# A change to a kernel

A Trainium2 kernel in Tile. Each change is traced through the code before it is run; then its result is given, and at the end why.

## The inputs

From the reference program:

~~~python
D_MODEL = 1024
BATCH = 1
SEQ = 256
DEPTH = 2
GRID_W = 64
CTX_LEN = 256
A_WIDTH = 512
A_GROUPS = 4
A_GROUP_DIM = A_WIDTH // A_GROUPS
A_CHUNK = 128
B_HEADS = 4
B_HEAD_DIM = 64
B_QK = B_HEADS * 2 * B_HEAD_DIM
B_V = B_HEADS * 2 * B_HEAD_DIM
Q_BLOCK = 128
ROPE_BASE = 10000.0
C_HEADS = 4
C_HEAD_DIM = 128
C_WIDTH = C_HEADS * C_HEAD_DIM
C_CONV = 3
GDN_CHUNK = 64
N_BRANCHES = 3
D_FF = 2816
FFN_CONV = 3
EPS = 1e-6
IN_SPLITS = (A_WIDTH, A_WIDTH, B_QK, B_QK, B_V, C_WIDTH, C_WIDTH, C_WIDTH, C_WIDTH,
             2 * C_HEADS, 2 * C_HEADS, N_BRANCHES * D_MODEL)
D_IN = sum(IN_SPLITS)
kernel_name = 'hybrid_gated_branch_diffusion_block'
~~~

The reference program's inputs, by name, type and shape:

~~~text
x: float32 [1, 256, 1024]
c: float32 [1, 1024]
ctx: float32 [1, 256, 1024]
c_ctx: float32 [1024]
w_mod: float32 [2, 1024, 6144]
b_mod: float32 [2, 6144]
norm1_g: float32 [2, 1024]
w_in: float32 [2, 1024, 7696]
sgu_norm_g: float32 [2, 4, 128]
sgu_w: float32 [2, 4, 128, 128]
sgu_b: float32 [2, 4, 128]
w_a_br: float32 [2, 512, 1024]
q_norm_g: float32 [2, 64]
k_norm_g: float32 [2, 64]
lambda_q1: float32 [2, 64]
lambda_k1: float32 [2, 64]
lambda_q2: float32 [2, 64]
lambda_k2: float32 [2, 64]
subln_g: float32 [2, 128]
w_b_br: float32 [2, 512, 1024]
conv_qkv_w: float32 [2, 3, 1536]
a_log: float32 [2, 2, 4]
dt_bias: float32 [2, 2, 4]
gdn_norm_g: float32 [2, 128]
w_c_br: float32 [2, 512, 1024]
w_o: float32 [2, 1024, 1024]
norm2_g: float32 [2, 1024]
w_up: float32 [2, 1024, 5632]
conv_ffn_w: float32 [2, 3, 5632]
w_down: float32 [2, 2816, 1024]
~~~

## The kernel

This version passes the check below. Parts that the changes do not touch are left out, as marked.

~~~python
import itertools
import math
from contextlib import ExitStack
import numpy as np
import concourse.bass as bass
import concourse.tile as tile
from concourse import mybir
F32 = mybir.dt.float32
F32R = mybir.dt.float32r
BF16 = mybir.dt.bfloat16
I32 = mybir.dt.int32
AF = mybir.ActivationFunctionType
ALU = mybir.AluOpType
AX = mybir.AxisListType
PSUM = bass.MemoryType.PSUM
L = 2
D = 1024
NT = 512
SEQ = 256
DFF = 2816
EPS = 1e-6
NEG = -30000.0
AHEAD = 300000
NFQ = 6
PO = {}
_o = 0
for _n, _w in (("bmod", 48), ("n1g", 8), ("n2g", 8), ("cq", 36), ("cf", 132), ("sg", 4), ("sub", 1), ("gn", 1),
               ("alog", 8), ("dtb", 8), ("qg", 64), ("kg", 64)):
    PO[_n] = (_o, _o + _w)
    _o += _w
NP = _o
NPP = PO["cq"][0]
CO = {}
# ... lines 34 to 38 left out
NCST = _o
NFIRST = CO["tri0"][0]
NKEEP = CO["mE"][0]
def shape_constants():
    c = np.zeros((128, NCST), np.float32)
    def put(name, a):
        s, e = CO[name]
        c[:, s:e] = np.asarray(a, np.float32).reshape(128, e - s)
# ... lines 47 to 69 left out
    put("eye4", np.tile(np.eye(32), (4, 1)))
# ... lines 71 to 74 left out
    col = (t % 64).astype(np.float32)[:, None] * inv
    cs, sn = np.zeros((SEQ, 2, 2, nf), np.float32), np.zeros((SEQ, 2, 2, nf), np.float32)
    for i, a in enumerate((row, col)):
        cs[:, i, 0] = cs[:, i, 1] = np.cos(a)
        sn[:, i, 0], sn[:, i, 1] = -np.sin(a), np.sin(a)
    put("cos", cs.reshape(2, 128, 64).transpose(1, 0, 2))
    put("sin", sn.reshape(2, 128, 64).transpose(1, 0, 2))
    return c
def host_layout(i):
# ... lines 84 to 92 left out
    def fm(a):
        l, k, m = a.shape
        return a.reshape(l, k // 128, 128, m // 128, 128).transpose(0, 3, 2, 1, 4)
# ... lines 96 to 108 left out
    def put(name, a):
        s, e = PO[name]
        pr[:, :, s:e] = a
    def cols(a):
        return a.reshape(L, -1, 128).transpose(0, 2, 1)
    def rep(a):
        return np.broadcast_to(a.reshape(L, 1, -1), (L, 128, a.reshape(L, -1).shape[1]))
# ... lines 116 to 121 left out
    put("sg", i["sgu_norm_g"].transpose(0, 2, 1))
    put("sub", i["subln_g"][:, :, None])
    put("gn", i["gdn_norm_g"][:, :, None])
    for name, key in (("alog", "a_log"), ("dtb", "dt_bias")):
# ... lines 126 to 135 left out
def body(tc, a, out, dbg=None):
    nc = tc.nc
    es = ExitStack()
    with es:
        _Kernel(tc, a, out, es, dbg).run()
class _Kernel:
    def __init__(self, tc, a, out, es, dbg):
        self._gt = (None, None)
        self.tc, self.nc, self.a, self.out, self.dbg = tc, tc.nc, a, out, dbg or {}
        pool = lambda n, b, **k: es.enter_context(tc.tile_pool(name=n, bufs=b, **k))
        self.cp = pool("cp", 1)
        self.wp = pool("wp", 2)
        self.hp = pool("hp", 1)
        self.sp = pool("sp", 1)
        self.tp = pool("tp", 3)
        self.dp = pool("dp", 1, space=bass.MemoryType.DRAM)
        self.ps = pool("ps", 1, space=PSUM)
    def dump(self, name, ap):
        if name in self.dbg:
            self.nc.sync.dma_start(out=self.dbg[name], in_=ap)
    def slot(self, i, name, shape, dt=F32):
        return self.sp.tile(shape, dt, tag=f"S{i}", name=name)
    def tmp(self, name, shape, dt=F32, tag="t2", bufs=None):
        return self.tp.tile(shape, dt, tag=tag, name=name, **({} if bufs is None else {"bufs": bufs}))
    def small(self, name, shape, tag=None, bufs=1):
        return self.cp.tile(shape, F32, tag=tag or name, name=name, bufs=bufs)
    BANKS = {"p": 2, "g": 3, "a": 2, "b": 1}
    def bank(self, tag, name):
        return self.ps.tile([128, 512], F32, tag=tag, name=name, bufs=self.BANKS[tag])
    def C(self, name):
        s, e = CO[name]
        return self.cst0[:, s:e] if e <= NFIRST else self.cst[:, s - NFIRST:e - NFIRST]
    def P(self, l, name, j=None, n=1):
        s, e = PO[name]
        par = self.part[:, l, :] if e <= NPP else self.par[l]
        off = 0 if e <= NPP else NPP
        if j is None:
            return par[:, s - off:e - off]
        return par[:, s - off + j:s - off + j + n]
    def tt(self, out, a, b, op):
        self.nc.vector.tensor_tensor(out=out, in0=a, in1=b, op=op)
    def mul(self, out, a, b):
        self.tt(out, a, b, ALU.mult)
    def add(self, out, a, b):
        self.tt(out, a, b, ALU.add)
    def sub(self, out, a, b):
        self.tt(out, a, b, ALU.subtract)
    def ts(self, out, a, s1, s2, op0, op1):
        self.nc.vector.tensor_scalar(out=out, in0=a, scalar1=s1, scalar2=s2, op0=op0, op1=op1)
    def stt(self, out, a, s, b, op0, op1):
        self.nc.vector.scalar_tensor_tensor(out=out, in0=a, scalar=s, in1=b, op0=op0, op1=op1)
    def act(self, out, a, f, scale=1.0, bias=0.0, **k):
        self.nc.scalar.activation(out, a, f, bias=bias, scale=scale, **k)
    def mm(self, out, lhsT, rhs, start=True, stop=True, **k):
        self.nc.tensor.matmul(out, lhsT, rhs, start=start, stop=stop, **k)
    def rsqrt(self, out, src, scale, bias, chain):
        nc = self.nc
        shape = list(out.shape)
        v, t = (self.cp.tile(shape, F32, tag="rsq" + n + chain, name="rsq" + n, bufs=1) for n in "vt")
        if isinstance(bias, float):
            self.ts(v, src, scale, bias, ALU.mult, ALU.add)
        else:
            self.stt(v, src, scale, bias, ALU.mult, ALU.add)
        nc.vector.tensor_scalar(out=t.bitcast(I32), in0=v.bitcast(I32), scalar1=1, scalar2=None,
                                op0=ALU.arith_shift_right)
        self.ts(out.bitcast(I32), t.bitcast(I32), -1.0, float(0x5F3759DF), ALU.mult, ALU.add)
        for _ in range(3):
            self.mul(t, out, out)
            self.stt(t, t, -0.5, v, ALU.mult, ALU.mult)
            self.stt(out, t, 1.5, out, ALU.add, ALU.mult)
    def split(self, hi, lo, src):
        self.act(hi, src, AF.Copy)
        self.sub(lo, src, hi.bitcast(F32))
    def wload(self, src, n):
        r = self.wp.tile([128, n], F32, tag="wr", name="wr", bufs=3)
        self.nc.sync.dma_start(out=r, in_=src)
        return r
    def wblock(self, src, n, step):
        hi, lo = [], []
        r = self.wload(src, n)
        for s in range(0, n, step):
            m = min(step, n - s)
            h = self.wp.tile([128, m], F32R, tag="wh", name="wh", bufs=4)
            o = self.wp.tile([128, m], F32R, tag="wl", name="wl", bufs=4)
            self.split(h, o, r[:, s:s + m])
            hi.append(h)
            lo.append(o)
        return hi, lo
    def mm3(self, ps, wh, wl, xh, xl, first, last):
        self.mm(ps, wh, xh, start=first, stop=False)
        self.mm(ps, wl, xh, start=False, stop=False)
        self.mm(ps, wh, xl, start=False, stop=last)
    def proj_fm(self, src, kt, xh, xl, c0, ps):
        wh, wl = self.wblock(src, kt * 128, 512)
        for k in range(kt):
            i, s = k // 4, slice(k % 4 * 128, k % 4 * 128 + 128)
            self.mm3(ps[:, :NT - c0], wh[i][:, s], wl[i][:, s], xh[:, k, c0:], xl[:, k, c0:], k == 0, k == kt - 1)
    def first_w(self, srcs, i):
        w = []
        for src in srcs:
            wh, wl = self.wblock(src[:, 4 * i:4 * i + 4].rearrange("p k m -> p (k m)"), 512, 512)
            w.append((wh[0], wl[0]))
        return w
    def proj_first(self, srcs, xh, xl, c0, pss):
        n = NT - c0
        for i in range(2):
            next(self.rest, None)
            for j0 in range(0, len(srcs), 4):
                js = range(j0, min(j0 + 4, len(srcs)))
                if i == 0 and j0 > 0:
                    next(self.rest, None)
                w = self.ahead or self.first_w([srcs[j] for j in js], i)
                self.ahead = None
                order = [(k, j) for k in range(4) for j in js]
                if i == 1:
                    order.sort(key=lambda t: t[1])
                for k, j in order:
                    s = slice(128 * k, 128 * k + 128)
                    kk = 4 * i + k
                    wh, wl = w[j - j0]
                    self.mm3(pss[j][:, :n], wh[:, s], wl[:, s], xh[:, kk, c0:], xl[:, kk, c0:], kk == 0, kk == 7)
    def run(self):
        nc = self.nc
        self.ahead = None
        xf, N = self.start()
        xsrc = self.a["xT"]
        for l in range(L):
            last = l == L - 1
            if l > 0:
                self.load_par(l)
            hh, hl = self.norm_end(N)
            c0 = 256 if last else 0
            xf, N = self.mixer(l, hh, hl, xsrc, c0)
            hh, hl = self.norm_end(N)
            N = self.ffn(l, hh, hl, xf, c0, self.mod(1, range(4), (9, 10)) if not last else iter(()))
            if not last:
                xsrc = self.dp.tile([128, 8, NT], F32, tag="xs", name="xs")
                for j in range(2):
                    nc.scalar.dma_start(out=xsrc[:, 4 * j:4 * j + 4], in_=xf.t[j])
        for j in range(2):
            nc.sync.dma_start(out=self.out[:, 4 * j:4 * j + 4], in_=xf.t[j][:, :, 256:512])
    def load_par(self, l, eng=None):
        self.par[l] = self.cp.tile([128, NP - NPP], F32, tag="par", name="par")
        (eng or self.nc.scalar).dma_start(out=self.par[l], in_=self.a["par"][:, l, NPP:])
    def start(self):
        nc = self.nc
        cT = self.cp.tile([128, 8, 2], F32, tag="cT", name="cT")
        nc.sync.dma_start(out=cT, in_=self.a["cT"])
        self.cst0 = self.cp.tile([128, NFIRST], F32, tag="cst0", name="cst0")
        nc.sync.dma_start(out=self.cst0, in_=self.a["cst"][:, :NFIRST])
        self.part = self.cp.tile([128, L, NPP], F32, tag="part", name="part")
        nc.sync.dma_start(out=self.part, in_=self.a["par"][:, :, :NPP])
        xf = self.load_x(self.a["xT"], nc.sync)
        self.par = {}
        self.sc = self.cp.tile([128, 8, 32], F32, tag="scond", name="scond")
        nc.vector.memset(self.sc, 0.0)
        self.act(self.sc[:, :, 0:2], cT, AF.Silu)
        self.modv = [self.small(f"modv{l}", [128, 48, 2]) for l in range(L)]
        self.nlam = {}
        order = [(g, kb) for g in (2, 0, 3, 1) for kb in range(2)]
        wm = {}
        for (g, kb), i in zip(order, (1, 2, 3, 6, 7, 8, 9, 10)):
            if g == 3 and kb == 0:
                self.ahead = self.first_w([self.a["wfm"][0, j] for j in range(4)], 0)
            wm[g, kb] = self.mod_load(0, g, kb, i)
        mods = itertools.islice(self.mod(0, (2, 0, 3, 1), (0,), "g", wm), 3, None, 4)
        N = self.norm_begin(0, 0, xf, 0, mods=mods)
        for k in range(8):
            self.norm_add(N, k)
        return xf, N
    def load_rest(self):
        nc = self.nc
        self.load_par(0, nc.sync)
        self.cst = self.cp.tile([128, NKEEP - NFIRST], F32, tag="cst", name="cst")
        nc.sync.dma_start(out=self.cst, in_=self.a["cst"][:, NFIRST:NKEEP])
        mk = self.tmp("mk", [128, 256])
        nc.sync.dma_start(out=mk, in_=self.a["cst"][:, NKEEP:])
        self.identb = self.cp.tile([128, 128], BF16, tag="identb", name="identb")
        nc.vector.tensor_copy(self.identb, self.C("ident"))
        self.maskb = self.cp.tile([128, 2, 128], BF16, tag="maskb", name="maskb")
        nc.vector.tensor_copy(self.maskb.rearrange("p a b -> p (a b)"), mk)
    def load_x(self, src, eng=None):
        t = [self.slot(4 + j, f"xf{j}", [128, 4, NT]) for j in range(2)]
        for j in range(2):
            (eng or self.nc.scalar).dma_start(out=t[j], in_=src[:, 4 * j:4 * j + 4])
        return _Two(t)
    def lam(self, l):
        nc = self.nc
        lt = self.tmp("lamt", [128, 256])
        nc.scalar.dma_start(out=lt, in_=self.a["lam"][l])
        v = lt.rearrange("p (a b d) -> p a b d", a=2, b=2)
        pr = self.tmp("lamp", [128, 2, 64])
        s = self.small("lams", [128, 2])
        self.mul(pr, v[:, :, 0], v[:, :, 1])
        nc.vector.tensor_reduce(out=s, in_=pr, axis=AX.X, op=ALU.add)
        self.act(s, s, AF.Exp)
        li = 0.8 - 0.6 * math.exp(-0.3 * l)
        t = self.nlam[l] = self.small("nlam", [128, 1])
        self.sub(t, s[:, 1:2], s[:, 0:1])
        nc.vector.tensor_scalar_add(t, t, -li)
    def mod_load(self, l, g, kb, slot):
        r = self.slot(slot, "wm", [128, 4, 512])
        self.nc.sync.dma_start(out=r, in_=self.a["wmod"][l, g, kb])
        return r
    def mod(self, l, groups, slots, tag="a", loaded=None):
        at = itertools.cycle(slots)
        for g in groups:
            pm = None
            for kb in range(2):
                r = self.mod_load(l, g, kb, next(at)) if loaded is None else loaded[g, kb]
                if pm is None:
                    pm = self.bank(tag, "pmod")
                for q in range(4):
                    self.mm(pm[32 * q:32 * q + 32, :], self.sc[:, 4 * kb + q, :], r[:, q, :], start=kb == 0, stop=kb == 1)
                if kb == 0:
                    yield
            m4 = self.tmp("m4", [128, 512])
            self.nc.vector.transpose(m4, pm)
            mv = m4.rearrange("p (j b r) -> p b j r", b=4, r=32)
            pc = self.bank("b", "pmc")
            for b in range(4):
                self.mm(pc[32 * b:32 * b + 32, 0:8], self.C("eye4"), mv[:, b, :, 0:2], tile_position=(0, 32 * b))
            self.add(self.modv[l][:, 4 * g:4 * g + 4, :], pc[:, 0:8].rearrange("p (j v) -> p j v", v=2),
                     self.P(l, "bmod", 4 * g, 4).unsqueeze(2).to_broadcast([128, 4, 2]))
            yield
    def norm_begin(self, l, n, xf, c0, slots=(), mods=None):
        N = dict(l=l, n=n, xf=xf, c0=c0, mods=mods, s=24 * n)
        N["xn"] = _Two([self.slot(i, "xn", [128, 4, NT]) for i in slots]) if slots else xf
        N["a1"] = self.small(f"a1_{l}{n}", [128, 8, 2])
        N["hh"] = self.hp.tile([128, 8, NT], F32R, tag="hh", name="hh")
        N["hl"] = self.hp.tile([128, 8, NT], F32R, tag="hl", name="hl")
        N["sum"] = self.tmp("sqs", [128, NT - c0], tag="go", bufs=4)
        if mods is None:
            self.norm_gain(N, 0, 8)
        return N
    def norm_gain(self, N, k0, k1):
        g = self.P(N["l"], "n2g" if N["n"] else "n1g", k0, k1 - k0).unsqueeze(2).to_broadcast([128, k1 - k0, 2])
        self.stt(N["a1"][:, k0:k1], self.modv[N["l"]][:, N["s"] + 8 + k0:N["s"] + 8 + k1, :], 1.0, g, ALU.add, ALU.mult)
    @staticmethod
    def halves(c0):
        return [(v, slice(256 * v, 256 * v + 256)) for v in range(c0 // 256, 2)]
    def norm_add(self, N, k):
        x, c0 = N["xf"], N["c0"]
        if k == 0:
            self.act(N["sum"], x[:, k, c0:], AF.Square)
        else:
            sq = self.tmp("sq", [128, NT - c0])
            self.act(sq, x[:, k, c0:], AF.Square)
            self.add(N["sum"], N["sum"], sq)
        if N["mods"] is None:
            for v, cs in self.halves(c0):
                self.nc.vector.tensor_scalar_mul(N["xn"][:, k, cs], x[:, k, cs], N["a1"][:, k, v:v + 1])
    def norm_end(self, N):
        c0, mods, hh, hl, xn, a1, s = (N[i] for i in ("c0", "mods", "hh", "hl", "xn", "a1", "s"))
        mv = self.modv[N["l"]]
        nt = (NT - c0) // 128
        halves = self.halves(c0)
        pss = self.bank("b", "pss")
        for t in range(nt):
            self.mm(pss[:, t:t + 1], N["sum"][:, t * 128:t * 128 + 128], self.C("ones")[:, 0:1])
        rs = self.small("rs", [128, 4], bufs=2)
        self.rsqrt(rs[:, :nt], pss[:, :nt], 1.0 / D, EPS, "n")
        pb = self.bank("a", "pb")
        for t in range(nt):
            self.mm(pb[:, 128 * t:128 * t + 128], rs[:, t:t + 1].to_broadcast([128, 128]), self.C("ident"))
        for k in range(8):
            if mods is None:
                self.mul(xn[:, k, c0:], xn[:, k, c0:], pb[:, :NT - c0])
                for v, cs in halves:
                    sh = mv[:, s + k, v:v + 1]
                    self.act(hh[:, k, cs], xn[:, k, cs], AF.Identity, bias=sh)
                    self.stt(hl[:, k, cs], xn[:, k, cs], sh, hh[:, k, cs].bitcast(F32), ALU.add, ALU.subtract)
        def rest():
            for k0 in (0, 4):
                for k in range(k0, k0 + 4):
                    self.mul(xn[:, k, c0:], xn[:, k, c0:], pb[:, :NT - c0])
                next(mods)
                self.norm_gain(N, k0, k0 + 4)
                for k in range(k0, k0 + 4):
                    for v, cs in halves:
                        sc, sh = a1[:, k, v:v + 1], mv[:, s + k, v:v + 1]
                        self.act(hh[:, k, cs], xn[:, k, cs], AF.Identity, scale=sc, bias=sh)
                        self.ts(xn[:, k, cs], xn[:, k, cs], sc, sh, ALU.mult, ALU.add)
                    self.sub(hl[:, k, c0:], xn[:, k, c0:], hh[:, k, c0:].bitcast(F32))
                yield
        self.rest = iter(()) if mods is None else rest()
        return hh, hl
    def mixer(self, l, hh, hl, xsrc, c0):
        self.l, self.hh, self.hl, self.c0 = l, hh, hl, c0
        g = self.gdn_begin()
        self.gdn_qv(g)
        self.gdn_beta(g)
        with self.tc.high_priority(offset=AHEAD):
            self.gdn_keys(g)
            U = self.gdn_solve(g)
        for _ in self.mod(l, range(4, 12), (5, 6, 7, 8, 9)):
            pass
        self.attn_project()
        with self.tc.high_priority(offset=AHEAD):
            self.gdn_intra(g)
            o = self.gdn_scan(g, U)
        ya = self.sgu()
        z = self.gdn_z()
        self.lam(l)
        yb = self.attn_core()
        yacc = self.branch(0, self.parts(ya, "ya", 4, 5), None, False)
        with self.tc.high_priority(offset=AHEAD):
            yc = self.gdn_out(o, z)
        yacc = self.branch(2, self.parts(yc, "yc", 4, 5), yacc, False)
        yh, yl = self.branch(1, self.parts(yb, "yb", 7, 8), yacc, True)
        xf = self.load_x(xsrc)
        N = self.norm_begin(l, 1, xf, c0, (6, 7))
        for m in range(8):
            p = self.bank("pg"[m % 2], "pwo")
            self.proj_fm(self.a["wo"][l, m], 8, _Two(yh), _Two(yl), c0, p)
            self.resid(l, 16, m, xf, p, c0, 0.5)
            self.norm_add(N, m)
        return xf, N
    def resid(self, l, s, m, xf, p, c0, scale):
        if self._gt[0] != (l, s):
            gt = self.small("gt", [128, 8, 2], bufs=2)
            self._gt = (l, s), gt
            self.nc.vector.tensor_scalar_mul(gt, self.modv[l][:, s:s + 8, :], scale)
        gt = self._gt[1]
        for v in range(c0 // 256, 2):
            cs = slice(256 * v, 256 * v + 256)
            ps = slice(256 * v - c0, 256 * v - c0 + 256)
            self.stt(xf[:, m, cs], p[:, ps], gt[:, m, v:v + 1], xf[:, m, cs], ALU.mult, ALU.add)
    def parts(self, y, name, s0, s1):
        h = self.slot(s0, name + "h", [128, 4, NT], F32R)
        lo = self.slot(s1, name + "l", [128, 4, NT], F32R)
        for k in range(4):
            self.split(h[:, k, self.c0:], lo[:, k, self.c0:], y[:, k, self.c0:])
        return h, lo
    def branch(self, i, y, acc, final):
        l, c0 = self.l, self.c0
        yh, yl = y
        n = NT - c0
        if acc is None:
            acc = [self.slot((6, 1)[j], f"yacc{j}", [128, 4, NT]) for j in range(2)]
        if final:
            oh = [self.slot((9, 3)[j], f"yoh{j}", [128, 4, NT], F32R) for j in range(2)]
            ol = [self.slot((2, 10)[j], f"yol{j}", [128, 4, NT], F32R) for j in range(2)]
        wb = None
        for m in range(8):
            pg = self.bank("p", "pg")
            self.proj_fm(self.a["wfm"][l, 20 + 8 * i + m], 8, self.hh, self.hl, c0, pg)
            sg = self.tmp("sg", [128, n])
            self.act(sg, pg[:, :n], AF.Tanh, scale=0.5)
            if m % 2 == 0:
                wb = self.wblock(self.a["wbr"][l, i, m // 2], 1024, 512)
            pb = self.bank("p", "pbr")
            for k in range(4):
                s = slice(k * 128, k * 128 + 128)
                self.mm3(pb[:, :n], wb[0][m % 2][:, s], wb[1][m % 2][:, s], yh[:, k, c0:], yl[:, k, c0:], k == 0, k == 3)
            dst = acc[m // 4][:, m % 4, c0:]
            if i == 0:
                self.stt(dst, sg, 1.0, pb[:, :n], ALU.add, ALU.mult)
            else:
                t = self.tmp("bt", [128, n])
                self.stt(t, sg, 1.0, pb[:, :n], ALU.add, ALU.mult)
                self.add(dst, dst, t)
            if final:
                self.split(oh[m // 4][:, m % 4, c0:], ol[m // 4][:, m % 4, c0:], dst)
        return (oh, ol) if final else acc
    def sgu(self):
        nc, l, c0 = self.nc, self.l, self.c0
        gu = self.slot(10, "gu", [128, 4, NT])
        for m in range(4):
            p = self.bank("p", "pu")
            self.proj_fm(self.a["wfm"][l, 16 + m], 8, self.hh, self.hl, c0, p)
            self.act(gu[:, m, c0:], p[:, :NT - c0], AF.Gelu_apprx_tanh)
        wb = self.tp.tile([128, 2, 4, 128], F32, tag="gS", name="sguwb", bufs=1)
        wT, bs = wb[:, 0], wb[:, 1]
        nc.scalar.dma_start(out=wT, in_=self.a["sguw"][l])
        nc.scalar.dma_start(out=bs, in_=self.a["sgub"][l].rearrange("p (g i) -> p g i", g=4))
        def use(gr, t0, p):
            gv = self.tmp("gv", [128, 2, 2, 128])
            self.act(gv, p.rearrange("p (t g c) -> p t g c", t=2, g=2), AF.Gelu_apprx_tanh)
            sq = self.tmp("gsq", [128, 2, 2, 128])
            self.act(sq, gv, AF.Square)
            ss = self.small("gss", [128, 2, 2], bufs=2)
            nc.vector.tensor_reduce(out=ss, in_=sq, axis=AX.X, op=ALU.add)
            self.rsqrt(ss, ss, 1.0 / 128, EPS, "s")
            self.mul(gv, gv, ss.unsqueeze(3).to_broadcast([128, 2, 2, 128]))
            pm = self.bank("g", "pmix")
            pv = pm.rearrange("p (g t i) -> p g t i", g=2, t=2)
            for t in range(2):
                for g in range(2):
                    self.mm(pv[:, g, t], gv[:, t, g, :], wT[:, 2 * gr + g, :])
            for g in range(2):
                G = 2 * gr + g
                mx = self.tmp("mx", [128, 2, 128])
                self.stt(mx, pv[:, g], self.P(l, "sg", G), bs[:, G].unsqueeze(1).to_broadcast([128, 2, 128]),
                         ALU.mult, ALU.add)
                d = gu[:, G, t0 * 128:t0 * 128 + 256].rearrange("p (t i) -> p t i", t=2)
                self.mul(d, d, mx)
        for gr in range(2):
            self.proj_tm(6 + gr, c0, lambda t0, p, gr=gr: use(gr, t0, p))
        self.dump(f"ya{l}", gu)
        return gu
    def proj_tm(self, g, c0, use):
        pairs = range(c0 // 256, 2)
        pt = {i: self.bank("p", f"ptm{i}") for i in pairs}
        for kb in range(2):
            wh, wl = self.wblock(self.a["wtm"][self.l, g, kb].rearrange("p k m -> p (k m)"), 1024, 512)
            for i in pairs:
                for tt in range(2):
                    o = pt[i][:, 256 * tt:256 * tt + 256]
                    xs = slice((2 * i + tt) * 128, (2 * i + tt) * 128 + 128)
                    for kk in range(4):
                        k = kb * 4 + kk
                        j, ws = kk // 2, slice(kk % 2 * 256, kk % 2 * 256 + 256)
                        f = k == 0 and tt == 0
                        self.mm(o, self.hh[:, k, xs], wh[j][:, ws], start=f, stop=False, skip_group_check=True)
                        self.mm(o, self.hl[:, k, xs], wh[j][:, ws], start=False, stop=False, skip_group_check=True)
                        self.mm(o, self.hh[:, k, xs], wl[j][:, ws], start=False, stop=k == 7, skip_group_check=True)
        for i in pairs:
            use(2 * i, pt[i])
    def attn_project(self):
        nc, l, c0 = self.nc, self.l, self.c0
        tabs = {}
        for nm in ("q", "k"):
            g = self.P(l, nm + "g")
            ct = self.small(f"ct{nm}", [128, 2, 64])
            st = self.small(f"st{nm}", [128, 2, 64])
            self.mul(ct, self.C("cos").rearrange("p (t d) -> p t d", t=2), g.unsqueeze(1).to_broadcast([128, 2, 64]))
            gs = g.rearrange("p (a b f) -> p a b f", a=2, b=2)[:, :, ::-1, :]
            for t in range(2):
                self.mul(st[:, t].rearrange("p (a b f) -> p a b f", a=2, b=2),
                         self.C("sin")[:, 64 * t:64 * t + 64].rearrange("p (a b f) -> p a b f", a=2, b=2), gs)
            tabs[nm] = (g, ct, st)
        qT = self.slot(7, "qhT", [128, 4, NT])
        kT = self.slot(8, "akT", [128, 4, NT])
        vB = self.slot(9, "vB", [128, 4, 512])
        self.aq, self.ak, self.av = qT, kT, vB
        self.qscale = self.small("qscale", [128, 4, 8])
        def use_qk(nm, dstT, gr):
            g, ct, st = tabs[nm]
            def use(t0, p):
                p8 = self.tmp("axq", [128, 2, 4, 64], tag="ta", bufs=3)
                self.act(p8, p.rearrange("p (t h d) -> p t h d", t=2, d=64), AF.Copy)
                sq = self.tmp("asq", [128, 2, 4, 64], tag="ta", bufs=3)
                self.act(sq, p8, AF.Square)
                ss = self.small("qkss", [128, 2, 4], bufs=2)
                nc.vector.tensor_reduce(out=ss, in_=sq, axis=AX.X, op=ALU.add)
                rs = self.small("qkrs", [128, 2, 4], bufs=2)
                self.rsqrt(rs, ss, 1.0 / 64, EPS, "q")
                xc = self.tmp("axc", [128, 2, 4, 64], tag="ta", bufs=3)
                if t0 == 0:
                    self.mul(xc, p8, g.unsqueeze(1).unsqueeze(1).to_broadcast([128, 2, 4, 64]))
                else:
                    xs = sq
                    self.mul(xc, p8, ct.unsqueeze(2).to_broadcast([128, 2, 4, 64]))
                    p5 = p8.rearrange("p t h (a b f) -> p t h a b f", a=2, b=2, f=16)
                    x5 = xs.rearrange("p t h (a b f) -> p t h a b f", a=2, b=2)
                    s5 = st.rearrange("p t (a b f) -> p t a b f", a=2, b=2)
                    for t in range(2):
                        for b in range(2):
                            self.mul(x5[:, t, :, :, b, :], p5[:, t, :, :, 1 - b, :],
                                     s5[:, t, :, b, :].unsqueeze(1).to_broadcast([128, 4, 2, 16]))
                    self.add(xc, xc, xs)
                if nm == "k":
                    self.mul(xc, xc, rs.unsqueeze(3).to_broadcast([128, 2, 4, 64]))
                else:
                    nc.vector.tensor_scalar_mul(self.qscale[:, t0:t0 + 2, 4 * gr:4 * gr + 4], rs, 0.125)
                pt = self.bank("a", "pqkT")
                pv = pt.rearrange("p (h t) -> p h t", h=2)
                for h in range(2):
                    for t in range(2):
                        nc.tensor.transpose(pv[:, h, 128 * t:128 * t + 128],
                                            xc[:, t, 2 * h:2 * h + 2, :].rearrange("p m d -> p (m d)"),
                                            self.C("ident"))
                self.act(dstT[:, 2 * gr:2 * gr + 2, 128 * t0:128 * t0 + 256], pv, AF.Copy)
            return use
        for gr in range(2):
            self.proj_tm(gr, 0, use_qk("k", kT, gr))
        for gr in range(2):
            self.proj_tm(2 + gr, 0, lambda t0, p, gr=gr: self.act(
                vB[:, t0:t0 + 2, 256 * gr:256 * gr + 256], p.rearrange("p (t c) -> p t c", t=2), AF.Copy))
        for gr in range(2):
            self.proj_tm(4 + gr, c0, use_qk("q", qT, gr))
    def attn_core(self):
        nc, l, c0 = self.nc, self.l, self.c0
        yb = self.slot(2, "yb", [128, 4, NT])
        gain = self.small("subg", [128, 1], bufs=2)
        li = 0.8 - 0.6 * math.exp(-0.3 * l)
        nc.vector.tensor_scalar_mul(gain, self.P(l, "sub"), 1.0 - li)
        for t in range(c0 // 128, 4):
            nk = 256 if t < 2 else 512
# ... lines 626 to 629 left out
            for h in range(4):
                pr = self.tp.tile([128, 2, 512], F32, tag="p4", name="pr", bufs=2)
# ... lines 632 to 635 left out
                for m in range(2):
# ... lines 637 to 640 left out
                    pss.append(p)
                self.stt(mx, mx, -1.0, qs, ALU.mult, ALU.mult)
                for m in range(2):
                    self.act(pr[:, m, :nk], pss[m][:, :nk], AF.Exp, scale=qs[:, m:m + 1], bias=mx[:, m:m + 1],
                             accum_out=sm[:, m:m + 1])
                w = self.small("w1", [128, 1], bufs=3)
                nc.vector.reciprocal(w, sm[:, 1:2])
                self.stt(w, w, sm[:, 0:1], self.nlam[l], ALU.mult, ALU.mult)
                nc.vector.tensor_copy(s0[:, h:h + 1], sm[:, 0:1])
                at = pr[:, 1, :nk]
                self.stt(at, pr[:, 1, :nk], w, pr[:, 0, :nk], ALU.mult, ALU.add)
                pT = self.bank("g", "paT")
                for j in range(nq):
# ... lines 654 to 669 left out
            self.act(yb[:, :, 128 * t:128 * t + 128], pT.rearrange("p (h t) -> p h t", h=4), AF.Copy,
                     scale=gain)
        self.dump(f"yb{l}", yb)
        return yb
    @staticmethod
    def cols(ap, t):
        v = ap.rearrange("p (c t) -> p c t", t=64)
        s = 4 * (t // 2)
        return v[:, s:s + 4:3, :] if t % 2 == 0 else v[:, s + 1:s + 3, :]
    def to_tiles(self, dst, src, c0, f):
        d = dst[:, c0:].rearrange("p (s c t) -> p s c t", c=4, t=64)
        v = src.rearrange("p (s c t) -> p s c t", c=4, t=64)
        self.act(d[:, :, 0:2], v[:, :, 0:4:3], f)
        self.act(d[:, :, 2:4], v[:, :, 1:3], f)
    def conv3(self, p, l, name, j, nt, dst, c0):
        w = [self.P(l, name, i * nt + j) for i in range(3)]
        n = NT - c0
        self.act(dst, p[:, :n], AF.Copy, scale=w[1])
        d = dst.rearrange("p (s t) -> p s t", t=SEQ)
        q = p[:, :n].rearrange("p (s t) -> p s t", t=SEQ)
        self.stt(d[:, :, 1:], q[:, :, :SEQ - 1], w[0], d[:, :, 1:], ALU.mult, ALU.add)
        self.stt(d[:, :, :SEQ - 1], q[:, :, 1:], w[2], d[:, :, :SEQ - 1], ALU.mult, ALU.add)
    def gdn_conv(self, j, dst, cc, ssp, p=None):
        l = self.l
        if p is None:
            p = self.bank("p", "pqkv")
            self.proj_fm(self.a["wfm"][l, j], 8, self.hh, self.hl, cc, p)
        t = self.tmp("cv", [128, NT - cc])
        self.conv3(p, l, "cq", j, 12, t, cc)
# ... lines 699 to 706 left out
    def gdn_begin(self):
# ... lines 708 to 712 left out
        pk = [self.bank("pag"[j // 2], "pqkv") for j in range(nf)]
        self.proj_first([self.a["wfm"][l, j] for j in range(nf)], self.hh, self.hl, 0, pk)
        if l == 0:
            self.load_rest()
# ... lines 717 to 723 left out
        l, c0 = self.l, self.c0
# ... lines 725 to 736 left out
    def gdn_beta(self, g):
# ... lines 738 to 740 left out
        wh = self.wp.tile([128, 128], F32R, tag="wh", name="wh", bufs=4)
        wl = self.wp.tile([128, 128], F32R, tag="wl", name="wl", bufs=4)
        self.split(wh, wl, wr)
        for k in range(8):
            s = slice(k * 16, k * 16 + 16)
            self.mm3(pba[:16, :], wh[:, s], wl[:, s], self.hh[:, k, :], self.hl[:, k, :], k == 0, k == 7)
        ba = self.tmp("ba", [128, NT])
        self.to_tiles(ba[:16, :], pba[:16, :], 0, AF.Copy)
# ... lines 749 to 753 left out
    def gdn_keys(self, g):
# ... lines 755 to 763 left out
        A = self.slot(3, "A", [128, 64, 4, 8])
        Ax = A.rearrange("p f t (y h) -> p t y h f", y=2)
        g.update(ktok=ktok, khT=khT, A=A)
        for t in range(4):
# ... lines 768 to 771 left out
            X = self.decay_rows(g, t)
# ... lines 773 to 778 left out
            self.add(e[:, 0], pv[:, 0], gp[:, 0])
            self.sub(e[:, 1], gp[:, 1], pv[:, 1])
            self.act(e, e, AF.Exp)
            pk = self.bank("g", "pgram")
            KK = pk[:, 0:256].rearrange("p (h f) -> p h f", h=4)
# ... lines 784 to 789 left out
    def mask(self, w):
        return self.maskb[:, w].rearrange("p (y f) -> p y f", y=2).unsqueeze(2).to_broadcast([128, 2, 4, 64])
    def decay_rows(self, g, t):
        X = self.tmp("Xe", [128, 2, 4, 64], tag="tg", bufs=4)
        self.mul(X, g["g"][:, t].rearrange("p (y h) -> p y h", y=2).unsqueeze(3).to_broadcast([128, 2, 4, 64]),
                 self.C("triS").rearrange("p (y f) -> p y f", y=2).unsqueeze(2).to_broadcast([128, 2, 4, 64]))
        return X
    def gdn_intra(self, g):
        nc, l, c0 = self.nc, self.l, self.c0
# ... lines 799 to 802 left out
        for t in range(4):
# ... lines 804 to 809 left out
            X = self.decay_rows(g, t)
# ... lines 811 to 813 left out
            e = self.tmp("E", [128, 2, 4, 64], tag="tg", bufs=4)
            self.sub(e, pe.rearrange("p (y h f) -> p y h f", y=2, h=4),
                     g["G"][:, t].rearrange("p (y h) -> p y h", y=2).unsqueeze(3).to_broadcast([128, 2, 4, 64]))
            self.act(e, e, AF.Exp)
            pk = self.bank("g", "pgram")
            QK = pk[:, 0:256].rearrange("p (h f) -> p h f", h=4)
# ... lines 820 to 824 left out
    def gdn_gates(self, pbt):
# ... lines 826 to 839 left out
        self.act(e, z, AF.Abs)
        self.act(e, e, AF.Exp, scale=-1.0)
        nc.vector.tensor_scalar_add(w, e, 1.0)
        self.act(sp, w, AF.Ln)
        nc.vector.tensor_scalar_add(d, w, -1.0)
        self.sub(d, e, d)
        nc.vector.reciprocal(w, w)
        self.mul(d, d, w)
        self.add(sp, sp, d)
        self.stt(sp, z, 0.0, sp, ALU.max, ALU.add)
        lnb, g, nega = sm("lnb"), sm("g"), self.small("g_nega", [128, 8])
        nc.vector.tensor_scalar_mul(lnb, sp[:, 0], -1.0)
# ... lines 852 to 866 left out
        G = G4[:, 0]
        eG, tail, gts = sm("eG"), sm("tail"), self.small("g_gts", [128, 2, 4, 8])
        self.act(eG, G, AF.Exp)
        self.sub(tail, G4[:, 1], G)
        self.act(tail, tail, AF.Exp)
        self.act(gts, G4[:, 2:4], AF.Exp)
# ... lines 873 to 875 left out
        self.mul(r1, r1, isf)
        self.sub(r2, beta, r1)
        nc.vector.tensor_scalar_add(r1, r1, 1.0)
        nc.vector.tensor_scalar_mul(neG, eG, -1.0)
        self.mul(gp, G, isf)
        self.stt(gp, gp, 2.0, G, ALU.mult, ALU.subtract)
        self.add(gp, gp, lnb)
        self.mul(tail, tail, r2)
        return dict(g=g, G=G, eG=eG, r1=r1, r2=r2, neG=neG, gp=gp, tail=tail, gts=gts)
    def gdn_scan(self, g, U):
        nc, l, c0 = self.nc, self.l, self.c0
        S = self.tp.tile([128, 2, 4, 128], F32, tag="gS", name="gS", bufs=1)
        res = []
        for s in range(2):
            out_s = c0 == 0 or s == 1
            o = {}
            for step in range(4):
                y = step // 2
                P = step if y == 0 else 3 - step
# ... lines 895 to 897 left out
            for P in range(2):
# ... lines 899 to 901 left out
                ss = self.small("goss", [128, 4], bufs=2)
                sc = self.small("gosc", [128, 4], bufs=2)
                nc.vector.tensor_reduce(out=ss, in_=sq, axis=AX.X, op=ALU.add)
                nc.vector.tensor_scalar_mul(sc, g["rq"][:, t], 128.0 ** -0.5)
                self.mul(ss, ss, sc)
                self.mul(ss, ss, sc)
                self.rsqrt(ss, ss, 1.0 / 128, EPS, "g")
                self.mul(ss, ss, sc)
                self.mul(ot, ot, ss.unsqueeze(2).to_broadcast([128, 4, 128]))
                res.append((t, ot))
        return res
    def gdn_solve(self, g):
        nc, l, A = self.nc, self.l, g["A"]
        X = self.tp.tile([128, 32, 32], F32, tag="t4a", name="sX", bufs=1)
# ... lines 916 to 920 left out
        Lm = self.tp.tile([128, 32, 32], F32, tag="t4b", name="sL", bufs=1)
        T = self.tp.tile([128, 1024], F32, tag="t4c", name="sT", bufs=1)
# ... lines 923 to 925 left out
        for j in range(31):
            n, m = 31 - j, j + 1
            tv = T[:, :n * m].rearrange("p (n m) -> p n m", m=m)
            self.mul(tv, X[:, j, j + 1:32].unsqueeze(2).to_broadcast([128, n, m]),
                     Lm[:, j, 0:m].unsqueeze(1).to_broadcast([128, n, m]))
            self.sub(Lm[:, j + 1:, :m], Lm[:, j + 1:, :m], tv)
        LC = self.tp.tile([128, 32, 32], F32, tag="t4a", name="sLC", bufs=1)
        nc.vector.transpose(LC.rearrange("p i t -> p (i t)"), Lf)
        Lt = self.tp.tile([128, 32, 32], F32, tag="t4c", name="sLt", bufs=1)
        nc.vector.tensor_copy(Lt, Lm.rearrange("p i c -> p c i"))
        LR = self.tp.tile([128, 32, 32], F32, tag="t4b", name="sLR", bufs=1)
        nc.vector.transpose(LR.rearrange("p i t -> p (i t)"), Lt.rearrange("p c i -> p (c i)"))
        Z = self.tp.tile([128, 32, 32], F32, tag="t4c", name="sZ", bufs=1)
        Af = A.rearrange("p f t y -> p f (t y)")
        for hb in range(2):
# ... lines 941 to 947 left out
            for a in range(2):
                r = slice(64 * a, 64 * a + 32)
                self.act(Z[r, 16 * hb:16 * hb + 16].rearrange("p a b -> p (a b)"), pz[r, :], AF.Copy, scale=-1.0)
        U = self.slot(3, "U", [128, 4, 2, 4, 64])
        LCv = LC.rearrange("p i (t y h) -> p t y h i", t=4, y=2)
# ... lines 953 to 985 left out
    def gdn_step(self, q, U, S, t, y, first, out_s, o, P):
# ... lines 987 to 989 left out
        R = [slice(0, 64), slice(64, 128)]
# ... lines 991 to 993 left out
        if not first:
# ... lines 995 to 999 left out
            for h in range(4):
                self.stt(rhs[:, h], pk[:, 128 * h:128 * h + 128], q["neG"][:, t, 4 * y + h:4 * y + h + 1], vtok[:, t, h],
                         ALU.mult, ALU.add)
        V = self.bank("g", "pV")
        for h in range(4):
# ... lines 1005 to 1007 left out
        vn = self.tp.tile([128, 2, 4, 128], F32, tag="t4" + "abc"[(2 * t + y) % 3], name="vn", bufs=1)
        self.mul(vn[:, 1], V4, b128("tail"))
        if out_s:
# ... lines 1011 to 1022 left out
            if P not in o:
                o[P] = self.tp.tile([128, 4, 128], F32, tag="go", name="go", bufs=4)
# ... lines 1025 to 1034 left out
        for a in range(2):
# ... lines 1036 to 1041 left out
            else:
                for h in range(4):
                    self.stt(S[:, d, h], S[:, d, h], q["gts"][:, a, t, 4 * y + h:4 * y + h + 1],
                             pS[:, 128 * h:128 * h + 128], ALU.mult, ALU.add)
    def gdn_z(self):
        l, c0 = self.l, self.c0
        z = self.slot(3, "z", [128, 4, NT])
        for m in range(4):
            p = self.bank("p", "pj")
            self.proj_fm(self.a["wfm"][l, 12 + m], 8, self.hh, self.hl, c0, p)
            self.act(z[:, m, c0:], p[:, :NT - c0], AF.Silu)
        return z
    def gdn_out(self, outs, z):
        nc, l = self.nc, self.l
        for t, ot in outs:
            p = self.bank("b", "pgT")
            for h in range(4):
                nc.tensor.transpose(p[:, 128 * h:128 * h + 128], ot[:, h, :], self.C("ident"))
            pv = p.rearrange("p (h a t) -> p h a t", h=4, a=2)
            for h in range(4):
                zc = self.cols(z[:, h, :], t)
                self.stt(zc, pv[:, h], self.P(l, "gn"), zc, ALU.mult, ALU.mult)
        self.dump(f"yc{l}", z)
        return z
    def ffn(self, l, hh, hl, xf, c0, mods):
        nc = self.nc
        n = NT - c0
        for hf in range(2):
            fh, fl = [], []
            for jj in range(11):
                j = hf * 11 + jj
                cv = []
                if j == 0:
                    ms = (0, 22, 1, 23)
                    first = {m: self.bank("pg"[m >= 22], "pup") for m in ms}
                    self.proj_first([self.a["wup"][l, m] for m in ms], hh, hl, c0,
                                    [first[m] for m in ms])
                for m in (j, 22 + j):
                    if m in first:
                        p = first[m]
                    else:
                        p = self.bank("pg"[m >= 22], "pup")
                        self.proj_fm(self.a["wup"][l, m], 8, hh, hl, c0, p)
                    t = self.tmp("fcv", [128, n], tag="ta", bufs=3)
                    self.conv3(p, l, "cf", m, 44, t, c0)
                    cv.append(t)
                    next(mods, None)
                self.act(cv[0], cv[0], AF.Silu)
                self.mul(cv[0], cv[0], cv[1])
# ... lines 1091 to 1094 left out
            if hf == 1 and l + 1 < L:
                N = self.norm_begin(l + 1, 0, xf, 0, (9, 10))
            for m in range(8):
                p = self.bank("pg"[m % 2], "pdn")
                for k0, kn in ((0, 8), (8, 3)):
                    wh, wl = self.wblock(self.a["wdn"][l, hf, m][:, k0:k0 + kn].rearrange("p k m -> p (k m)"),
                                         kn * 128, 512)
                    for k in range(kn):
                        i, s = k // 4, slice(k % 4 * 128, k % 4 * 128 + 128)
                        kk = k0 + k
                        self.mm3(p[:, :n], wh[i][:, s], wl[i][:, s], fh[kk // 4][:, kk % 4, :n], fl[kk // 4][:, kk % 4, :n],
                                 kk == 0, kk == 10)
# ... lines 1107 to 1109 left out
            if hf == 0:
                for _ in mods:
                    pass
        return N if l + 1 < L else None
class _Two:
    def __init__(self, tiles):
        self.t = tiles
    def __getitem__(self, key):
        p, k, c = key
        return self.t[k // 4][p, k % 4, c]
def kernel(**inputs):
# ... lines 1121 to 1125 left out
    for n, v in lay.items():
        arrays[f"in_{n}_dram"] = v
        aps[n] = nc.dram_tensor(f"in_{n}_dram", v.shape, mybir.dt.from_np(v.dtype), kind="ExternalInput").ap()
    out = nc.dram_tensor("out_0_dram", (128, 8, SEQ), F32, kind="ExternalOutput").ap()
# ... lines 1130 to 1135 left out
~~~

## The check

Each version is built for the chip and then run in the instruction-level simulator with its race detector on. The run must end, and the outputs must be finite and agree with the reference within bounds. A version can fail by a data race, a semaphore race, a deadlock, NaN or inf, wrong values, a read of memory that it has not written, or a refusal by the build. The simulator fills memory that was never written with NaN and refuses most reads of bytes that still belong to an earlier tile. Tile gives a tile its slot at its first write; tiles of one tag take their slots in the order in which the code first writes them, while other ready work may be reordered; a deadlock over slots is found when the kernel is built.

## Change 1, to the kernel above

~~~diff
--- before.py
+++ after.py
@@ -406,18 +406,26 @@
                     self.act(hh[:, k, cs], xn[:, k, cs], AF.Identity, bias=sh)
                     self.stt(hl[:, k, cs], xn[:, k, cs], sh, hh[:, k, cs].bitcast(F32), ALU.add, ALU.subtract)
         def rest():
-            for k0 in (0, 4):
-                for k in range(k0, k0 + 4):
-                    self.mul(xn[:, k, c0:], xn[:, k, c0:], pb[:, :NT - c0])
-                next(mods)
-                self.norm_gain(N, k0, k0 + 4)
-                for k in range(k0, k0 + 4):
-                    for v, cs in halves:
-                        sc, sh = a1[:, k, v:v + 1], mv[:, s + k, v:v + 1]
-                        self.act(hh[:, k, cs], xn[:, k, cs], AF.Identity, scale=sc, bias=sh)
-                        self.ts(xn[:, k, cs], xn[:, k, cs], sc, sh, ALU.mult, ALU.add)
-                    self.sub(hl[:, k, c0:], xn[:, k, c0:], hh[:, k, c0:].bitcast(F32))
-                yield
+            for k in range(4):
+                self.mul(xn[:, k, c0:], xn[:, k, c0:], pb[:, :NT - c0])
+            next(mods)
+            self.norm_gain(N, 0, 4)
+            for k in range(4):
+                for v, cs in halves:
+                    sc, sh = a1[:, k, v:v + 1], mv[:, s + k, v:v + 1]
+                    self.act(hh[:, k, cs], xn[:, k, cs], AF.Identity, scale=sc, bias=sh)
+                    self.ts(xn[:, k, cs], xn[:, k, cs], sc, sh, ALU.mult, ALU.add)
+                self.sub(hl[:, k, c0:], xn[:, k, c0:], hh[:, k, c0:].bitcast(F32))
+            yield
+            next(mods)
+            self.norm_gain(N, 4, 8)
+            for k in range(4, 8):
+                for v, cs in halves:
+                    self.stt(xn[:, k, cs], xn[:, k, cs], a1[:, k, v:v + 1], pb[:, cs], ALU.mult, ALU.mult)
+                    sh = mv[:, s + k, v:v + 1]
+                    self.act(hh[:, k, cs], xn[:, k, cs], AF.Identity, bias=sh)
+                    self.stt(hl[:, k, cs], xn[:, k, cs], sh, hh[:, k, cs].bitcast(F32), ALU.add, ALU.subtract)
+            yield
         self.rest = iter(()) if mods is None else rest()
         return hh, hl
     def mixer(self, l, hh, hl, xsrc, c0):
~~~

### Trace

1. Diff inventory. There is one hunk, in `norm_end`, inside the generator `rest()`.
   - The loop `for k0 in (0, 4)` is unrolled. For k=0..3 the statements stay in the same order: `mul` by `pb`, `next(mods)`, `norm_gain(N, 0, 4)`, `act`/`ts`/`sub`, `yield`.
   - For k=4..7 the separate `mul` by `pb` before `next(mods)` is gone.
   - In its place, after `norm_gain(N, 4, 8)`, comes `stt(xn, xn, a1, pb[:, cs], mult, mult)` per half. Then come `act(hh, xn, Identity, bias=sh)` and `stt(hl, xn, sh, hh, ADD, SUBTRACT)`.
   - Touched: `xn` (here `xf`, tags S4/S5), `hh`, `hl`, `a1`, `modv[0]`, and `pb` (PSUM tag "a", 2 banks). No tag, shape or manual semaphore changes.

2. When it runs. `self.rest = iter(()) if mods is None else rest()`. Only `start()` passes `mods`, with l=0, n=0, c0=0, slots=(). So `N["xn"] = xf`, s=0, and `halves(0)` gives v=0 on 0:256 and v=1 on 256:512. The other three norms take the `mods is None` path, which is untouched.

3. Iterator counts. `self.mod` over (2, 0, 3, 1) yields twice per group, giving indices 0..7. `islice(..., 3, None, 4)` delivers indices 3 and 7. The first `next(mods)` finishes groups 2 and 0. The second finishes groups 3 and 1. The new code still calls it exactly twice, so no StopIteration is raised inside the generator. The two yields remain, so every `next(self.rest, None)` in `proj_first` meets the same stages.

4. Who writes `a1` and `sh` for k=4..7? Group g writes `modv[:, 4*g:4*g+4]`, so group 3 writes 12..15 and group 1 writes 4..7. `norm_gain(N, 4, 8)` reads `modv[8+4:8+8]` = 12..15 and writes `a1[:, 4:8]`. For k=4, `sh` reads `modv[4]`; for k=7, `modv[7]`. Both are written during the second `next(mods)`, before the first new read in code order. The first half reads 8..11 and 0..3 as before.

5. Algebra. Old: xn = x·pb, then hh = round(xn·a1 + sh), xn = xn·a1 + sh, hl = xn − hh. New: xn = (x·a1)·pb, hh = round(xn + sh), hl = (xn + sh) − hh. The product is reordered, which costs only fp32 rounding. The residual is still taken against the stored `hh`, so hh+hl reproduces the value. No factor is lost: k=4..7 get `pb` once, inside the stt.

6. Slices. `pb[:, cs]` is indexed in absolute columns, where the old code used `pb[:, :NT - c0]`. Would c0=256 misplace it? This path has c0=0 only (step 2), so v=1 reads 256:512 of a 512-column bank, filled by four 128-column matmuls with nt=4. Every read column is written.

7. Operand rules. In the new `scalar_tensor_tensor`, in0 is SBUF fp32, the scalar `a1[:, k, v:v+1]` is a [128,1] SBUF pointer and in1 is PSUM. The Trainium skill's PSUM page allows a Vector instruction one tensor input from PSUM, and this has exactly one. All start at partition 0. The output equals in0 at identical addresses, so there is no partial overlap. The `hl` stt has two SBUF inputs, both from partition 0. Its F32R output and `hh.bitcast(F32)` input match the form used by the other branch of the same function.

8. Does anyone read `xn` later expecting the shift in it? After the change `xn` for k=4..7 lacks `sh`. Its readers are `rest()` itself and, earlier, `norm_add`. `mixer` builds its own `xf` with `self.load_x(xsrc)` from `a["xT"]` and returns that; `run` overwrites the old name. The missing shift is not consumed.

9. Could `norm_add`'s reads of x meet the in-place write? `act(sq, x[:, k, c0:], Square)` is traced in `start()`, ahead of `rest()`. The sums also feed `pss`, `rs` and `pb`, which the new stt reads, so the squares are complete through data.

10. PSUM slots, the real question. Tag "a" has 2 banks, and `pb` takes one. `gdn_begin` makes `pk` with `"pag"[j // 2]`, so j=2 and j=3 want tag "a". `pk[2]` gets the other bank and `pk[3]` must have the bank of `pb` or wait for it. In `proj_first`, i=0, j0=0, the first writes of `pk[0..3]` are traced after the first `next(self.rest)` but before the second. So the first write of `pk[3]` precedes the last reads of `pb` in code order. That was true before too, but those reads then needed only `xn` and `pb`.

11. The new chain is: `pk[3]` first write → release of `pb` → stt k=4..7 → `a1[4:8]` → `modv` group 3 → `pmc` → `m4` → `pmod`, which is TensorE matmuls traced after `pk[3]`'s. Does this close a cycle? Each resource on the chain:
    - `pmod` is tag "g" with 3 banks. Groups 2, 0, 3, 1 take them in turn, each freed by its transpose. `pk[4]` and `pk[5]`, if present, are first written later in code order.
    - `pmc` is tag "b" with 1 bank. `pss` is freed by `rsqrt`, and each `pmc` by its add.
    - `m4` is tag "t2" with 3 slots, freed by the eye4 matmuls.
    - The weights are the `wm` tiles, loaded in `start()` in S1..S3 and S6..S10. No "wh"/"wl" slot is needed, so the four held by the blocked `pk[3]` group do not matter.

    Nothing on the chain needs `pk[3]` or any tag-"a" bank.

12. TensorE executes in issue order, so the mod matmuls must be placed ahead of `pk[3]`'s first matmul. The check states that first writes within one tag keep code order and that other ready work may be reordered. The mod matmuls are ready work in tags "g" and "b", with no data edge from `pk[3]`, so an acyclic schedule exists. The wait costs time only. Whether the count `nf` is 4 or 6 is left out; either way the second stage comes after `pk[3]`'s first write and before the i=1 matmuls.

13. Are `hh[4..7]` and `hl[4..7]` ready for their readers? The i=0 matmuls read kk 0..3 only. The i=1 matmuls read kk 4..7, traced after the second stage. The half-wide writes cover all 512 columns of each k. Cross-engine order (ScalarE `hh` → VectorE `hl` → TensorE) comes from tracked tile dependencies.

14. Bank sharing. `pb` is read only by VectorE, for k=4..7 now after the mod chain, and `pk[3]` takes the bank only after its release. No two engines touch it unordered.

15. Weighing. Values, slices, operand rules and iterator counts close. The riskiest new access is the late read `pb[:, cs]`, which holds a tag-"a" bank across later TensorE work. It is closed by `"g"` being passed to `self.mod` and by `pmc` using "b", so no cycle forms. A build-time slot deadlock is the remaining risk. The forecast is a pass.

Verdict before the run: it passes the check (chance of passing: 86 in 100).

### Result

The version passed the check.

## Why change 1 passed

A near version read memory that it had not written, or went out of bounds:

~~~text
RuntimeError: Attempt to read data for sbuf tensor hh_131 (id: 35) accessed memory that's uninitialized
~~~

From that version to this one:

~~~diff
--- before.py
+++ after.py
@@ -426,5 +426,5 @@
                     self.act(hh[:, k, cs], xn[:, k, cs], AF.Identity, bias=sh)
                     self.stt(hl[:, k, cs], xn[:, k, cs], sh, hh[:, k, cs].bitcast(F32), ALU.add, ALU.subtract)
-                yield
+            yield
         self.rest = iter(()) if mods is None else rest()
         return hh, hl
~~~

The easiest place to break was how far `rest()` runs between pauses. `proj_first` advances it with `next(self.rest, None)` once at the start of each `i`, and once more under `if i == 0 and j0 > 0`. `"pag"[j // 2]` allows at most six sources, so there are two or three calls. This version pauses twice: after k=0..3, and after the whole loop `for k in range(4, 8)`. The second call therefore writes all of `hh` and `hl` for k=4..7 before the `i == 1` matmuls read kk 4..7.

In the near version the second `yield` stood inside that loop, so finishing k=7 needed five calls. Three calls reach only k=5 and two only k=4. `proj_first` then read planes of `hh` that nothing had written, which is the message's uninitialized `hh_131`; the message does not name the plane. The only differing line is that `yield`'s indentation.

The deciding rule comes from the code and the message: a generator stage must finish every write that its reader needs, because `next(self.rest, None)` does not drain it.

The longer hold on `pb` also built without a slot deadlock: the second `next(mods)` uses banks "g" and "b", not "a".

On a chip. No chip run of this version is shown, and a pass in the simulator leaves that open.

The trace in hindsight. The forecast was right. Step 3 (two yields remain, the same stages) with step 13 (k=4..7 written before the `i == 1` matmuls) decides it. The pass settles the doubt of steps 10 to 12 about `pk[3]` waiting for the bank of `pb`: the build found no slot deadlock. It also bears out steps 5 and 8: the reordered product stays within the bounds, and the shift missing from `xn` harms nothing. Step 12 leaned on the left-out `nf`, but treated both counts. Its claim that an acyclic schedule exists reasoned about the builder's reordering, which the run confirms only for this build.

To carry over. When a generator that fills a tile is unrolled or re-indented, count the consumer's `next` calls against the yields and check that each stage has written every plane read before the following call. If a PSUM read moves behind other work, also check that this work needs no bank of the held tag that comes free only after that read.
